# A change to a kernel

A Trainium2 kernel in Tile. Each change is traced through the code before it is run; then its result is given, and at the end why.

## The inputs

From the reference program:

~~~python
D_MODEL = 1024
BATCH = 1
SEQ = 1024
DEPTH = 1
CTX_LEN = 256
GRID_W = 64
ROPE_BASE = 10000.0
NORM_EPS = 1e-6
DA_HEADS = 4
DA_QK_DIM = 64
DA_V_DIM = 2 * DA_QK_DIM
DA_WIDTH = DA_HEADS * DA_V_DIM
Q_BLOCK = 128
GLA_HEADS = 4
GLA_K_DIM = 64
GLA_V_DIM = 128
GLA_WIDTH = GLA_HEADS * GLA_V_DIM
GLA_GATE_RANK = 16
GLA_GATE_TAU = 16.0
GLA_CHUNK = 64
MIX_WIDTH = DA_WIDTH + GLA_WIDTH
IN_PROJ_SIZES = (DA_HEADS * 2 * DA_QK_DIM, DA_HEADS * 2 * DA_QK_DIM, DA_WIDTH,
                 GLA_HEADS * GLA_K_DIM, GLA_HEADS * GLA_K_DIM, GLA_WIDTH, GLA_WIDTH,
                 GLA_GATE_RANK, GLA_GATE_RANK)
IN_PROJ_DIM = sum(IN_PROJ_SIZES)
N_GROUPS = 4
EXPERTS_PER_GROUP = 8
N_EXPERTS = N_GROUPS * EXPERTS_PER_GROUP
TOP_K = 2
EXPERT_HIDDEN = 512
DISPATCH_BLOCK = 128
kernel_name = "hymba_diffattn_gla_hiermoe_dit_block"
_drawn_inputs = setup_inputs
def setup_inputs(seed: int = 0) -> dict:
    key = jax.random.key(seed)
    ks = jax.random.split(key, 24)
    f32 = jnp.float32
    D = D_MODEL
    nrm = lambda k, shape, s: jax.random.normal(k, shape, f32) * s
    gain = lambda k, shape: 1.0 + 0.02 * jax.random.normal(k, shape, f32)
    return {
        "x": nrm(ks[0], (BATCH, SEQ, D), 1.0),
        "c": nrm(ks[1], (BATCH, D), 1.0),
        "ctx": nrm(ks[2], (BATCH, CTX_LEN, D), 1.0),
        "c_ctx": nrm(ks[3], (D,), 1.0),
        "w_ada": nrm(ks[4], (DEPTH, D, 6 * D), 0.5 * D ** -0.5),
        "b_ada": nrm(ks[5], (DEPTH, 6 * D), 0.02),
        "norm_mix_g": gain(ks[6], (DEPTH, D)),
        "norm_ffn_g": gain(ks[7], (DEPTH, D)),
        "w_in": nrm(ks[8], (DEPTH, D, IN_PROJ_DIM), D ** -0.5),
        "da_lambda": nrm(ks[9], (DEPTH, 4, DA_QK_DIM), 0.1),
        "da_subln_g": gain(ks[10], (DEPTH, DA_V_DIM)),
        "gla_gate_w2": nrm(ks[11], (DEPTH, 2, GLA_GATE_RANK, GLA_HEADS * GLA_K_DIM), GLA_GATE_RANK ** -0.5),
        "gla_gate_b": nrm(ks[12], (DEPTH, 2, GLA_HEADS * GLA_K_DIM), 0.1),
        "gla_norm_g": gain(ks[13], (DEPTH, GLA_V_DIM)),
        "w_out": nrm(ks[14], (DEPTH, MIX_WIDTH, D), MIX_WIDTH ** -0.5),
        "router_group_w": nrm(ks[15], (DEPTH, D, N_GROUPS), D ** -0.5),
        "router_group_b": nrm(ks[16], (DEPTH, N_GROUPS), 0.01),
        "router_expert_w": nrm(ks[17], (DEPTH, D, N_EXPERTS), D ** -0.5),
        "router_expert_b": nrm(ks[18], (DEPTH, N_EXPERTS), 0.01),
        "expert_w_gate": nrm(ks[19], (DEPTH, N_EXPERTS, D, EXPERT_HIDDEN), D ** -0.5),
        "expert_w_up": nrm(ks[20], (DEPTH, N_EXPERTS, D, EXPERT_HIDDEN), D ** -0.5),
        "expert_w_down": nrm(ks[21], (DEPTH, N_EXPERTS, EXPERT_HIDDEN, D), EXPERT_HIDDEN ** -0.5),
        "final_norm_g": gain(ks[22], (D,)),
    }
def setup_inputs(seed=0):
    import zlib
    import numpy as np
    out = dict(_drawn_inputs(seed))
    spreads = {}
    factors = {'norm_mix_g': 7.206,
     'norm_ffn_g': 5.058,
     'da_lambda': 8.0,
     'da_subln_g': 35.648,
     'gla_gate_b': 6.14,
     'gla_norm_g': 8.0,
     'router_group_b': 21.824,
     'router_expert_b': 21.643,
     'final_norm_g': 24.199}
    for name, (base, spread) in spreads.items():
        noise = np.random.default_rng([zlib.crc32(name.encode()), seed]).standard_normal(out[name].shape)
        drawn = base * np.exp(spread * noise) if base else spread * noise
        out[name] = jnp.asarray(drawn.astype(out[name].dtype))
    for name, factor in factors.items():
        out[name] = (out[name] * factor).astype(out[name].dtype)
    return out
~~~

## The kernel

This version passes the check below. Parts that the changes do not touch are left out, as marked.

~~~python
import math
import os
from collections import deque
from itertools import count, islice
from contextlib import ExitStack
import numpy as np
import concourse.bass as bass
import concourse.tile as tile
from concourse import mybir
from concourse._compat import with_exitstack
from concourse.masks import make_identity
F32 = mybir.dt.float32
# ... lines 13 to 19 left out
PSUM = bass.MemoryType.PSUM
DRAM = bass.MemoryType.DRAM
P = 128
D = 1024
KD = D // P
T = 1024
L = 256
NT = T // P
NL = L // P
NA = NT + NL
TA = T + L
EPS = 1e-6
DH = 4
GH = 4
NE = 32
HID = 512
RING, HB, NB = (1, 1, 6, 5, 2, 0), 4, 0
PARTS = 3
GROUPS = ((0, 3), (3, 5), (5, 8))
ORDER = [g * 8 + i for i in range(8) for g in range(4)]
NAT = 2
RAW = 1
LAST = 4
FIN = ((0, 1, 2), (3, 4, 5, 6, 7))
AGR = ((0, 4), (4, 4), (8, 2))
GPC = 512
ASTEPS = (("O0", 1), ("Q11", 1), ("C10", 2), ("L10", 2), ("C11", 2), ("L11", 2), ("E01", 1), ("T01", 2), ("M11", 1),
          ("T21", 2), ("C01", 2), ("C21", 2), ("L01", 2), ("S0", 1), ("E11", 1), ("Q00", 0), ("F", 3), ("V0", 2),
# ... lines 48 to 54 stand in the diff
LAM0 = 0.8 - 0.6 * math.exp(0.0)
UNITS = [("q", 256), ("klr", 288), ("v0", 256), ("v1", 256), ("r0", 256), ("r1", 256),
         ("dv0", 256), ("dv1", 256), ("d0", 256), ("d1", 256), ("d2", 256), ("d3", 256)]
UOFF, _o = {}, 0
for _n, _w in UNITS:
    UOFF[_n] = (_o, _w)
    _o += _w
def f32(ap):
    return ap.bitcast(F32)
@with_exitstack
def body(ctx, tc, io, out, dbg=None):
    nc = tc.nc
    dbg = dbg or (lambda *a: None)
    const = ctx.enter_context(tc.tile_pool(name="const", reuse_waits="tile", bufs=1))
    dram = ctx.enter_context(tc.tile_pool(name="dram", reuse_waits="tile", bufs=1, space=DRAM))
    ident = const.tile([P, P], F32, name="ident")
    make_identity(nc, ident)
    def load_const(name, shape, eng=nc.scalar, src=None):
        t = const.tile(shape, F32, name="c_" + name)
        eng.dma_start(t, io[name] if src is None else src)
        return t
    def row_bcast(ap, n):
        return bass.AP(tensor=ap.tensor, offset=ap.offset, ap=[[0, P], [1, n]])
# ... lines 78 to 96 left out
    class WeightRing:
        def __init__(self):
            wg = io["w_gate"].rearrange("e (p k) f -> e p k f", k=KD)
            wu = io["w_up"].rearrange("e (p k) f -> e p k f", k=KD)
            wd = io["w_down"].rearrange("e (p k) f -> e p k f", k=4)
            self.src, self.tiles, self.used, self.pools = [], [], 0, []
            def half(w, e, n):
                return [w[ORDER[e]][:, hf * n:hf * n + n] for hf in range(2)]
            self.src += half(wg, 0, 4)
# ... lines 106 to 115 stand in the diff
        def load(self, eng=nc.sync):
# ... lines 117 to 123 stand in the diff
                    t = [self.pools[RAW].tile([P, D], F32, name="raw_o", bufs=2) for _ in range(2)]
                    for j in range(2):
                        eng.dma_start(t[j].rearrange("p (k f) -> p k f", k=k // 2), src[:, j * k // 2:(j + 1) * k // 2])
                else:
                    t = self.buffer(i)
                    eng.dma_start(t.rearrange("p (k f) -> p k f", k=k), src)
                    t = [t[:, j * D:(j + 1) * D] for j in range(2)]
                self.tiles.append(t)
# ... lines 132 to 134 left out
        def rest(self):
            i = len(self.tiles)
            self.tiles.append(None)
            if i % sum(RING) == RAW:
                return [self.pools[RAW].tile([P, D], F32, name="raw_o", bufs=2) for _ in range(2)]
            return self.buffer(i).rearrange("p (t d) -> p t d", t=2)
        def add(self, pool, n, eng=nc.sync):
            self.pools += [pool] * n
            for _ in range(n):
                self.load(eng)
# ... lines 145 to 152 stand in the diff
    sub_g = load_const("sub_g", [P, 1])
    bcol = load_const("bcol", [P, 2, KD])
    ncol = load_const("ncol", [P, KD])
    ones = const.tile([P, 1], F32R, name="ones")
    nc.vector.memset(f32(ones), 1.0)
    dr_eP = [dram.tile([P, 512], F32, name=f"dr_eP{t}") for t in range(NT)]
# ... lines 159 to 162 left out
    dr_q = [[dram.tile([P, T], F32, name=f"dr_q{h}{s}") for s in range(2)] for h in range(DH)]
# ... lines 164 to 166 left out
    dr_h2 = dram.tile([T, D], F32, name="dr_h2")
    dr_x2 = dram.tile([T, D], F32, name="dr_x2")
    dr_gv = [dram.tile([P, 512], F32, name=f"dr_gv{t}") for t in range(NA)]
    dr_mix = [dram.tile([P, KD - 1, P], F32, name=f"dr_mix{t}") for t in range(NT)]
    class Weave:
# ... lines 172 to 175 left out
        def tick(self, dt):
# ... lines 177 to 179 left out
            while self.queue and len(self.active) < self.width:
                self.active.append([self.now, self.queue.popleft()])
            for a in list(self.active):
                if a[0] <= self.now:
                    d = next(a[1], None)
                    if d is None:
# ... lines 186 to 188 left out
        def drain(self):
            while self.active or self.queue or self.then and (self.then.active or self.then.queue):
                self.tick(1.0)
    ip = ExitStack()
    hp = ip.enter_context(tc.tile_pool(name="hp", reuse_waits="tile", bufs=1))
# ... lines 194 to 197 left out
    wp = ip.enter_context(tc.tile_pool(name="wp", reuse_waits="tile", bufs=1))
    pp = ip.enter_context(tc.tile_pool(name="pp", reuse_waits="tile", bufs=1, space=PSUM))
    def split_units():
        pieces = [(n, i) for n in UORDER for i in range(4)]
        raws = {}
        def load(j):
            if j < len(pieces):
                n, i = pieces[j]
                off, w = UOFF[n]
                raws[j] = wp.tile([P, 2 * 288], F32, name="wraw", bufs=3)[:, :2 * w]
                nc.sync.dma_start(raws[j], io["w_in"][:, KD * off + i * 2 * w:KD * off + (i + 1) * 2 * w])
# ... lines 209 to 211 left out
        for j, (n, i) in enumerate(pieces):
# ... lines 213 to 217 left out
            raw = raws.pop(j).rearrange("p (k w) -> p k w", w=w)
            nc.scalar.activation(hi, raw, AF.Copy)
# ... lines 220 to 223 left out
    wgen = split_units()
    ada = ip.enter_context(ExitStack())
    ap = ada.enter_context(tc.tile_pool(name="ada", reuse_waits="tile", bufs=1))
    wv = io["w_ada"].rearrange("(p k) j -> p k j", k=KD)
    xts, ssqs = {}, {}
    def tile_load(t):
        src = io["ctx"][t * P:(t + 1) * P] if t < NL else io["x"][(t - NL) * P:(t - NL + 1) * P]
        xts[t] = ap.tile([P, D], F32, name="xt", bufs=6)
        nc.sync.dma_start(xts[t], src)
# ... lines 233 to 237 left out
    def pair_scale(g):
        *_, r = rsqrt(ap, ssqs[g], 1.0 / D, [P, 2], f"n1{g % 2}")
        for i in range(2):
            t = 2 * g + i
            nc.scalar.activation(xts[t], xts[t], AF.Copy, scale=r[:, i:i + 1])
    def modulated(g, k, dst, src):
        c = 1 if 2 * g < NL else 0
        sc, sh = modT[:, 1, k, c:c + 1], modT[:, 0, k, c:c + 1]
        if g == 0 and k % 2 == 0:
            nc.scalar.activation(dst, src, AF.Identity, scale=sc, bias=sh)
        else:
            nc.vector.tensor_scalar(dst, src, sc, sh, op0=OP.mult, op1=OP.add)
    def pair_transpose(g, kp):
        pt = pp.tile([P, 2, 256], F32, name="t", bufs=DEL["T"])
        for j in range(2):
# ... lines 253 to 259 stand in the diff
    def pair_parts(g, kp, xm):
        ks, sl = slice(2 * kp, 2 * kp + 2), slice(2 * g * P, (2 * g + 2) * P)
        nc.scalar.activation(hThi[:, ks, sl], xm, AF.Copy)
        nc.vector.tensor_tensor(hTlo[:, ks, sl], xm, f32(hThi[:, ks, sl]), op=OP.subtract)
    def start_chain():
        ssq = ap.tile([P, 2], F32, name="ssq0", bufs=1)
# ... lines 266 to 270 left out
        for i, r in enumerate(rsqrt(ap, ssq, 1.0 / D, [P, 2], "n0")):
            if i in (4, 8):
                yield
        for t in range(2):
            nc.gpsimd.tensor_scalar(xts[t], xts[t], r[:, t:t + 1], 1.0, op0=OP.mult, op1=OP.mult)
        yield
# ... lines 277 to 296 stand in the diff
        nc.scalar.preload_act_table_set("natural_log_exp_and_others")
        sils = ap.tile([P, 4, KD], F32R, name="sils")
        nc.vector.tensor_copy(sils[:, :2], sil)
        nc.vector.tensor_tensor(sils[:, 2:], sil, f32(sils[:, :2]), op=OP.subtract)
        chain = start_chain()
        pss = [pp.tile([P, 512], F32, name="acc", bufs=DEL["ACC"]) for _ in range(DEL["ACC"])] + [
            pp.tile([P, 512], F32, name="g", bufs=DEL["G"]) for _ in range(4 - DEL["ACC"])]
        wts = []
        def ada_load():
            i = len(wts)
            if i < 2 * KD:
                wts.append(ap.tile([P, D], F32, name="wada", bufs=DEL["AW"]))
                nc.sync.dma_start(wts[i], wv[:, i // 2, i % 2 * D:(i % 2 + 1) * D])
        def ada_split(j):
            if j < 2 * KD:
                hi, lo = (ap.tile([P, D], F32R, name=n, bufs=DEL["AB"]) for n in ("wadh", "wadl"))
                nc.scalar.activation(hi, wts[j], AF.Copy)
                nc.vector.tensor_tensor(lo, wts[j], f32(hi), op=OP.subtract)
                parts[j] = hi, lo
        def ada_step(j):
            for i, w in enumerate(parts.pop(j)):
# ... lines 318 to 320 left out
        pt = pp.tile([P, 512], F32, name="g", bufs=DEL["G"])[:, :64].rearrange("p (s k v) -> p s k v", s=2, k=KD)
        def row(n):
            r = ap.tile([P, D], F32, name="wada", bufs=DEL["AW"])[:4, :512]
            if n % 2:
                nc.scalar.activation(r, pss[n][:4], AF.Copy)
            else:
                nc.vector.tensor_copy(r, pss[n][:4])
            for b in range(4):
                nc.tensor.transpose(pt[:, n // 2, n % 2 * 4 + b], r[:, b * P:(b + 1) * P], ident[:4, :4])
# ... lines 330 to 335 left out
        for j in range(2 * KD):
# ... lines 337 to 339 left out
            if j + 6 == 2 * KD:
                next(wgen)
                for t in range(2, 6):
                    tile_load(t)
            next(chain, 0)
            if j == 2 * KD - 1:
                for n in range(2):
                    row(n)
# ... lines 348 to 357 stand in the diff
                                       ncol[:, :, None].to_broadcast([P, KD, 2]), op0=OP.add, op1=OP.mult)
    dbg("modT", modT)
    def bform(n, t):
        w = UOFF[n][1]
        ps = pp.tile([P, 512], F32, name="acc", bufs=DEL["ACC"])
        ts = slice(t * P, (t + 1) * P)
        for k in range(KD):
            hi, lo = W[n][k // 4]
            mm3(ps[:, :w], ((hThi[:, k, ts], hTlo[:, k, ts]), (hi[:, k % 4], lo[:, k % 4])),
# ... lines 367 to 369 left out
        return ps
    def next_piece(i, n):
        n = max(n - DEL["NP"], 4)
        for _ in range(min(i * 4 // n, 4), min((i + 1) * 4 // n, 4)):
            next(wgen, 0)
    def gvalue(i, t):
        while normed[0] <= t // 2:
            side.tick(0.5)
        ps = bform(f"v{i}", t)
        gvs = wp.tile([P, 256], F32, name="gvs", bufs=2)
        nc.scalar.activation(gvs, ps[:, :256], AF.Copy)
# ... lines 381 to 390 stand in the diff
        pair_scale(1)
        for g in range(1, NA // 2):
            side.add(pair_chain(g))
        for t0, t1 in ((0, 2), (2, 4), (4, NA)):
            for i in range(2):
                for t in range(t0, t1):
                    gvalue(i, t)
                    if (t0, i) == (0, 0):
                        next(wgen)
                        next(wgen)
# ... lines 401 to 406 stand in the diff
    gla = ExitStack()
    gl = gla.enter_context(tc.tile_pool(name="gl", side="right", reuse_waits="tile", bufs=1))
    sall = gl.tile([P, NA, GH, P], F32, name="sall")
    el = gl.tile([P, GH, NA, 2], F32, name="el")
    e12 = gl.tile([P, GH, NA], F32, name="e12")
    bord = list(range(NL - 1, -1, -1)) + list(range(NA - 1, NL - 1, -1))
    done = dict(klr=0, rec=0)
    p1s = ExitStack()
    sp = p1s.enter_context(tc.tile_pool(name="p1", reuse_waits="tile", bufs=2))
# ... lines 416 to 418 left out
    def klr_chain(t, kk, st):
        gv = sp.tile([P, 512], F32, name="gv")
        nc.sync.dma_start(gv, dr_gv[t])
        yield DEL["k0"]
        pt = pp.tile([P, 512], F32, name="t", bufs=DEL["T"])
        nc.tensor.transpose(pt[:98, :P], f32(st), ident)
        lrT = sp.tile([98, P], F32R, name="lrT")
        nc.scalar.activation(lrT, pt[:98, :P], AF.Copy)
        yield DEL["k1"]
        z = pp.tile([P, 512], F32, name="g", bufs=DEL["G"])
# ... lines 429 to 434 left out
        yield DEL["ln"]
# ... lines 436 to 438 left out
        nc.scalar.activation(mh, m, AF.Copy)
        yield DEL["k7"]
        nc.vector.tensor_tensor(ml, m, f32(mh), op=OP.subtract)
        yield DEL["k3"]
        nc.tensor.matmul(sums_ps[:20], hmR[:, t], mh, start=(t == 0), stop=False)
        nc.tensor.matmul(sums_ps[:20], hmR[:, t], ml, start=False, stop=(t == NA - 1))
        b = pp.tile([P, GH, 2, 64], F32, name="g", bufs=DEL["G"])
# ... lines 446 to 455 left out
        yield DEL["k6"]
        kb = kk.rearrange("p (h c) -> p h c", h=GH)[:, :, None, :].to_broadcast([P, GH, 2, 64])
        nc.vector.tensor_tensor(ki, ki, kb, op=OP.mult)
        yield DEL["k4"]
        ds = pp.tile([P, GH, P], F32, name="g", bufs=DEL["G"])
# ... lines 461 to 464 left out
        if t >= NL:
            yield DEL["k5"]
            pt = pp.tile([P, 512], F32, name="t", bufs=DEL["T"])
# ... lines 468 to 470 left out
            nc.scalar.activation(kiT, pt, AF.Copy)
            nc.sync.dma_start(dr_kT[t - NL], kiT)
        done["klr"] += 1
    def recurrence():
        while done["klr"] < NA:
            yield DEL["r0"]
        srow = sp.tile([20, 512], F32, name="m")
        nc.vector.tensor_copy(srow, sums_ps[:20])
        yield DEL["r1"]
        pt = pp.tile([P, 512], F32, name="t", bufs=DEL["T"])
# ... lines 481 to 490 left out
        for i in range(NA - 1):
            for d, order in ((0, ford), (1, bord)):
# ... lines 493 to 497 left out
                if prev is not None:
                    eng.tensor_tensor(sall[rows_, cur], sall[rows_, cur], sall[rows_, prev], op=OP.add)
                eng.tensor_tensor(sall[rows_, cur], sall[rows_, cur], e_b, op=OP.mult)
            yield DEL["r2"]
        done["rec"] = 1
    def ada_rest():
        ws = []
        def load():
# ... lines 506 to 512 stand in the diff
        def finish(j):
            acc = accs.pop(j)
            brow = sp.tile([1, 512], F32, name="brow", bufs=1)
            nc.scalar.dma_start(brow, io["b_rest"][:, j * 512:(j + 1) * 512])
# ... lines 517 to 523 stand in the diff
            nc.tensor.matmul(ps[:1], ones, ah, start=True, stop=False)
            nc.tensor.matmul(ps[:1], ones, al, start=False, stop=True)
            nc.vector.tensor_tensor(brow, ps[:1], brow, op=OP.add)
            nc.sync.dma_start(dr_mod[:, j * 512:(j + 1) * 512], brow)
            if j // 2 in (1, 2):
                c0 = j % 2 * 512
                orow = sp.tile([P, 512], F32, name="ah", bufs=1)[:1]
                src, dst = brow.rearrange("o (c k) -> o c k", k=KD), orow.rearrange("o (k c) -> o c k", k=KD)
                if j // 2 == 1:
                    nc.vector.tensor_copy(dst, src)
                else:
                    gain = sp.tile([P, 512], F32, name="al", bufs=1)[:1]
                    nc.scalar.dma_start(gain, io["ffn_g"][:, c0:c0 + 512])
                    yield DEL["ar2"]
                    nc.vector.scalar_tensor_tensor(dst, src, 1.0, gain.rearrange("o (c k) -> o c k", k=KD),
# ... lines 539 to 541 left out
        for j in range(8):
            acc = sp.tile([P, 512], F32, name="aacc", bufs=2)
            accs[j] = acc
            for k in range(KD):
                w = ws[j * KD + k]
# ... lines 547 to 552 left out
                yield DEL["ar"]
                if k == 4 and j:
                    yield from finish(j - 1)
        yield DEL["ar1"]
        yield from finish(7)
    def query_chain(t, qd):
        yield DEL["q0"]
        pt = pp.tile([P, 512], F32, name="t", bufs=DEL["T"])
# ... lines 561 to 563 left out
        nc.scalar.activation(qT, pt, AF.Copy)
        nc.sync.dma_start(dr_qT[t], qT)
    late = Weave(4)
    side = Weave(DEL["w2"], late)
    with tc.manual_schedule(engines=COMPUTE):
        raw = sp.tile([P, 512], F32, name="m")[:98]
        nc.scalar.dma_start(raw, io["gate_raw"])
        gate_m = sp.tile([98, 1], F32, name="gate_m", bufs=1)
        nc.scalar.dma_start(gate_m, io["gate_m"])
# ... lines 573 to 576 left out
        nc.scalar.dma_start(raw[:, :256], io["tri"].rearrange("p a b -> p (a b)"))
        nc.scalar.dma_start(raw[:, 256:456], io["hmask"].rearrange("p a b -> p (a b)"))
        nc.vector.tensor_copy(triR.rearrange("p a b -> p (a b)"), raw[:, :256])
        nc.vector.tensor_copy(hmR.rearrange("p a b -> p (a b)"), raw[:, 256:456])
        sums_ps = pp.tile([P, 512], F32, name="sums", bufs=1)
        side.add(ada_rest())
        for t in range(NA):
            ps = bform("klr", t)
            while t - done["klr"] >= 3:
                side.tick(0.5)
            kk = sp.tile([P, 256], F32, name="kk", bufs=3)
            nc.scalar.activation(kk, ps[:, :256], AF.Copy)
# ... lines 589 to 595 stand in the diff
            side.add(klr_chain(t, kk, st))
            side.tick(0.6)
            next_piece(t, NA)
        side.add(recurrence())
        for i in range(2):
            for t in range(NT):
                ps = bform(f"r{i}", NL + t)
                gs = sp.tile([P, 256], F32, name="gs", bufs=4)
                nc.scalar.activation(gs, ps[:, :256], AF.Exp, scale=-1.0)
                nc.scalar.activation(gs, gs, AF.Ln, bias=1.0)
                nc.scalar.activation(gs, gs, AF.Exp, scale=-1.0)
                def gate(t=t, i=i, gs=gs, ps=ps):
                    yield DEL["gs"]
                    nc.vector.tensor_tensor(gs, gs, ps[:, :256], op=OP.mult)
                    nc.sync.dma_start(dr_gs[t][:, i * 256:(i + 1) * 256], gs)
                late.add(gate())
# ... lines 612 to 614 left out
        for t in range(NT):
            eP = sp.tile([P, 512], F32, name="eP")
            nc.sync.dma_start(eP, dr_eP[t])
            ps = bform("q", NL + t)
            qd = sp.tile([P, GH, 2, 64], F32, name="ki")
            qb = ps[:, :256].rearrange("p (h c) -> p h c", h=GH)[:, :, None, :].to_broadcast([P, GH, 2, 64])
# ... lines 621 to 625 left out
    p1s.close()
    dbg("sall", sall)
    gp = gla.enter_context(tc.tile_pool(name="gp", side="right", reuse_waits="tile", bufs=2))
# ... lines 629 to 631 left out
    sp2 = ip.enter_context(tc.tile_pool(name="p2", reuse_waits="tile", bufs=2))
    rope = sp2.tile([P, 2, T], F32, name="rope", bufs=1)
    def output_chain(t):
# ... lines 635 to 641 left out
        gs = gp.tile([P, 512], F32, name="gs")
        nc.sync.dma_start(gs, dr_gs[t])
# ... lines 644 to 649 left out
        yield DEL["o0"] + (DEL["o00"] if t == 0 else 0.0)
        for hb in range(2):
            sc = pp.tile([P, 2, 2, P], F32, name="g", bufs=DEL["G"])
# ... lines 653 to 655 left out
            yield DEL["o6"]
# ... lines 657 to 685 left out
        pt = pp.tile([P, 512], F32, name="t", bufs=DEL["T"])
# ... lines 687 to 697 left out
    def evacuate(h, qk, c0, cn, ps):
# ... lines 699 to 701 left out
        src = ps[:, :cn]
        if c0:
# ... lines 704 to 710 left out
            src = t1
            yield DEL["e0"]
        nc.scalar.activation(hi, src, AF.Copy, scale=sc)
        yield DEL["e1"]
        nc.vector.scalar_tensor_tensor(lo, src, sc, f32(hi), op0=OP.mult, op1=OP.subtract)
# ... lines 716 to 719 left out
    def unit_d(h):
# ... lines 721 to 724 left out
        for i, (qk, c0, cn) in enumerate(chunks):
            ps = pp.tile([P, 512], F32, name="acc", bufs=DEL["ACC"])
            cs = slice(c0, c0 + cn)
            for k in range(KD):
                hi, lo = W[f"d{h}"][k // 4]
                ws = slice(qk * P, (qk + 1) * P)
# ... lines 731 to 737 left out
    with tc.manual_schedule(engines=COMPUTE):
# ... lines 739 to 745 left out
        for i in range(2):
            for t in range(NA):
                ps = bform(f"dv{i}", t)
# ... lines 749 to 761 left out
    rwp = ring_pool.enter_context(tc.tile_pool(name="rwp", side="right", reuse_waits="tile", bufs=1))
# ... lines 763 to 778 left out
    ring_a = ring_pool.enter_context(tc.tile_pool(name="ring_a", side="right", reuse_waits="tile", bufs=1))
    hs = ExitStack()
    hp_ = [hs.enter_context(tc.tile_pool(name="head0", side="right", reuse_waits="tile", bufs=1))]
# ... lines 782 to 790 left out
    with tc.manual_schedule(engines=COMPUTE):
        first = [load_qk(0, m) for m in range(2)]
# ... lines 793 to 797 left out
    rows_p = ctx.enter_context(tc.tile_pool(name="rows", reuse_waits="tile", bufs=1))
    gt1, gt2, A, B = [rows_p.tile([P, D], F32, name=n) for n in ("r_gt1", "r_gt2", "r_A", "r_B")]
    hp_.append(hs.enter_context(tc.tile_pool(name="head1", side="right", reuse_waits="tile", bufs=1)))
# ... lines 801 to 806 left out
    before = rows_p.tile([P, P], BF16, name="before")
# ... lines 808 to 818 left out
    pp = aps.enter_context(tc.tile_pool(name="at_ps", reuse_waits="tile", bufs=1, space=PSUM))
    for i in range(2):
        pp.tile([P, 4, P], F32, name="w", bufs=2)
    for i in range(2):
        pp.tile([P, TA], F32, name=f"S{i}")
    scores = count()
    def score_tile():
        return pp.tile([P, TA], F32, name=f"S{next(scores) % 2 ^ 1}")
    mixs, ys = {}, {}
    def split_w_out():
        raws = []
        def load():
            j = len(raws)
            if j < KD:
                raws.append(rawp.tile([P, D], F32, name="raw_o", bufs=2))
                r0 = (j + GH) % KD * P
# ... lines 835 to 865 left out
    with tc.tile_pool(name="at1", reuse_waits="tile", bufs=1) as a1, tc.tile_pool(name="at2", reuse_waits="tile", bufs=2) as a2:
        HS = {}
# ... lines 868 to 877 left out
                         on=a2.tile([P, NT, P], F32, name="on"),
# ... lines 879 to 883 left out
        def qk(n, m):
            h, qt = divmod(n, NT)
            st = HS[h]
# ... lines 887 to 889 left out
            S = PT[n]["S"][m] = score_tile()
# ... lines 891 to 937 left out
        def values(q, seg):
            st = HS[q * 2 // NT]
# ... lines 940 to 958 left out
        def norms(q):
            h, qp = divmod(q, NT // 2)
            st = HS[h]
# ... lines 962 to 966 left out
        def finish(h):
            st = HS.pop(h)
# ... lines 969 to 987 left out
        NP = DH * NT // 2
# ... lines 989 to 997 left out
                    mx = a2.tile([P, TA], F32, name="p1", bufs=2)[:, :(KD - 1) * P].rearrange("p (k c) -> p k c", c=P)
# ... lines 999 to 1055 left out
        rawp = ring_pool.enter_context(tc.tile_pool(name="raw", side="right", reuse_waits="tile", bufs=1))
        wsp = wo.enter_context(tc.tile_pool(name="wsplit", side="right", reuse_waits="tile", bufs=1))
# ... lines 1058 to 1066 left out
    ring_m = ctx.enter_context(tc.tile_pool(name="ring_m", reuse_waits="tile", bufs=1))
    fin = ctx.enter_context(tc.tile_pool(name="fin", reuse_waits="tile", bufs=1))
# ... lines 1069 to 1073 left out
    wp = [fin.tile([P, 2, NT], F32R, name=f"wp{k}") for k in range(2)]
    nx = fin.tile([P, 2], I32, name="nx")
    rts, ops = ExitStack(), ExitStack()
    rt = rts.enter_context(tc.tile_pool(name="rt", reuse_waits="tile", bufs=1))
    lg = rt.tile([P, NT, 36], F32, name="lg")
    S = fin.tile([P, NT + 1, NE], BF16, name="S")
# ... lines 1080 to 1085 left out
    def route(g):
# ... lines 1087 to 1089 left out
        last = t1 == NT
# ... lines 1091 to 1125 left out
        nc.tensor.matmul(pos, before, Es, start=True, stop=False)
# ... lines 1127 to 1164 left out
        dv, w1, w2 = [til(x, [], pool=fin) for x in ("dv", "w1", "w2")]
# ... lines 1166 to 1219 left out
    o2 = o2s.enter_context(tc.tile_pool(name="op", reuse_waits="tile", bufs=2))
# ... lines 1221 to 1239 left out
        pt = w0.tile([P, 512], F32, name="w")
# ... lines 1241 to 1254 left out
        pt = w0.tile([P, 512], F32, name="w")
        nc.tensor.matmul(pt[:, :36], one, cr, start=True, stop=True)
        nc.vector.tensor_tensor(rb, pt[:, :36], rb, op=OP.add)
    def norm_chain(t):
        last = t == NT - 1
# ... lines 1260 to 1308 left out
        for g, (_, t1) in enumerate(GROUPS):
# ... lines 1310 to 1331 left out
    with tc.manual_schedule():
# ... lines 1333 to 1337 left out
        for _ in mix_chain(2):
# ... lines 1339 to 1344 left out
        y0, w0, rp, y1, w1 = [ops.enter_context(tc.tile_pool(name=n, reuse_waits="tile", bufs=1, space=PSUM))
# ... lines 1346 to 1353 left out
        for t in range(2, NT):
# ... lines 1355 to 1370 left out
            if t in (3, 4):
                weights.add(ring_m, (RING[2] - DEL["rm"] + t - 3) // 2)
        wo.close()
        xgp = ring_pool.enter_context(tc.tile_pool(name="xgp", side="right", reuse_waits="tile", bufs=1))
        xgb = [xgp.tile([P, D], F32, name=f"xg{i}") for i in range(3)]
        ring_b = ring_pool.enter_context(tc.tile_pool(name="ring_b", side="right", reuse_waits="tile", bufs=1))
        weights.add(ring_b, RING[3])
        while side.active or side.queue:
            side.tick(DEL["dr"])
        for _ in route(len(GROUPS) - 1):
            pass
    o2s.close()
    rts.close()
    ops.close()
# ... lines 1385 to 1388 left out
    with tc.tile_pool(name="ring_c", reuse_waits="tile", bufs=1) as ring_c, \
            tc.tile_pool(name="ex", reuse_waits="tile", bufs=2) as ex, \
            tc.tile_pool(name="ex_ps", reuse_waits="tile", bufs=2, space=PSUM) as pp:
        XH, HT = {}, {}
        def scatter(y, idx):
            return nc.gpsimd.indirect_dma_start(out=dr_x2, out_offset=bass.IndirectOffsetOnAxis(ap=idx, axis=0),
                                                in_=y, in_offset=None, bounds_check=T - 1, oob_is_err=False,
                                                       compute_op=OP.add)
        def gather(e):
            o = ORDER[e]
            nc.gpsimd.indirect_dma_start(out=xgb[e % 3], out_offset=None, in_=dr_h2,
                                         in_offset=bass.IndirectOffsetOnAxis(ap=tok[:, o:o + 1], axis=0),
                                         bounds_check=T - 1, oob_is_err=False)
        def tokens(e):
            xg = xgb[e % 3]
            xh = ex.tile([P, KD, P], F32R, name="xh", bufs=1)
            xl = ex.tile([P, KD, P], F32R, name="xl", bufs=1)
            XH[e] = (xh, xl)
            for hb in range(2):
                pt = pp.tile([P, 4, P], F32, name="t")
                for b in range(4):
                    nc.tensor.transpose(pt[:, b], xg[:, (hb * 4 + b) * P:(hb * 4 + b + 1) * P], ident)
                hs = slice(hb * 4, hb * 4 + 4)
                nc.scalar.activation(xh[:, hs], pt, AF.Copy)
                nc.vector.tensor_tensor(xl[:, hs], pt, f32(xh[:, hs]), op=OP.subtract)
        def halves(raw):
            hi, lo = [ex.tile([P, D], F32R, name=n, bufs=HB) for n in ("hi", "lo")]
            nc.scalar.activation(hi, raw, AF.Copy)
            nc.vector.tensor_tensor(lo, raw, f32(hi), op=OP.subtract)
            return [(hi[:, c * 512:(c + 1) * 512], lo[:, c * 512:(c + 1) * 512]) for c in range(2)]
        def split():
            return [part for raw in next(weights) for part in halves(raw)]
        def up(ps, e, kk, part):
            xh, xl = XH[e]
            mm3(ps, ((xh[:, kk], xl[:, kk]), part), kk == 0, kk == KD - 1)
        def activate(e, g, u):
            sg = ex.tile([P, HID], F32, name="sg", bufs=1)
            nc.scalar.activation(sg, g, AF.Silu)
            hh = HT[e] = ex.tile([P, HID], F32, name="hh", bufs=1)
            nc.vector.tensor_tensor(hh.rearrange("p (k c) -> p c k", k=4), sg.rearrange("p (c k) -> p c k", k=4),
                                    u.rearrange("p (c k) -> p c k", k=4), op=OP.mult)
        def hidden(e):
            hh = HT[e]
            pt = pp.tile([P, 4, P], F32, name="t")
# ... lines 1433 to 1443 stand in the diff
            HT[e] = th, tl, tf
        def down_split():
            ws = next(weights) + next(weights)
            return ws, [halves(w) for w in ws[:PARTS]]
        def down(e, ws, parts):
            th, tl, tf = HT.pop(e)
            y = Y[e] = pp.tile([P, 2, 512], F32, name="y")
            for kk in (*range(PARTS, 4), *range(PARTS)):
                for n in range(2):
                    start, stop = kk == PARTS % 4, kk == PARTS - 1
                    if kk < PARTS:
                        mm3(y[:, n], ((th[:, kk], tl[:, kk]), parts[kk][n]), start, stop)
# ... lines 1456 to 1468 stand in the diff
            o = ORDER[e]
            ye = Z[e] = result(e)
            nc.vector.scalar_tensor_tensor(ye, Y.pop(e).rearrange("p a b -> p (a b)"), wsl[:, o:o + 1], gt2,
                                           op0=OP.mult, op1=OP.mult)
            if e >= NE - LAST:
                nc.vector.tensor_tensor(XL[e], ye, XL[e], op=OP.add)
                return
            s = scatter(ye, tok[:, o:o + 1]).ins
            for other in scats[-3:]:
                tc.declare_no_dep(s, other, reason="tokens of another group")
            for same in scats[-4:-3] or stores:
                after(s, same)
            scats.append(s)
        Y, Z, XL, outs = {}, {}, {}, []
        def rows(e, tile):
            XL[e] = tile
            s = nc.gpsimd.indirect_dma_start(
                out=tile, out_offset=None, in_=dr_x2,
                in_offset=bass.IndirectOffsetOnAxis(ap=tok[:, ORDER[e]:ORDER[e] + 1], axis=0),
                bounds_check=T - 1, oob_is_err=False).ins
            for i, other in enumerate(scats):
                if i % 4 != e % 4:
                    tc.declare_no_dep(s, other, reason="tokens of another group")
            after(s, scats[e - 4])
# ... lines 1493 to 1498 left out
        weights.tokens = bulk_load
        ssq = fin.tile([P, NT + LAST], F32, name="ssq_f")
        def square(src, c):
            nc.scalar.activation(jk, src, AF.Square, accum_out=ssq[:, c:c + 1])
        def bulk_square(b):
            for i in range(2):
                square(xf[b][:, i], 2 * b + i)
        def bulk_store(b, r):
            for i in range(2):
                t = 2 * b + i
                V.scalar_tensor_tensor(xf[b][:, i], xf[b][:, i], r[:, i:i + 1], fg, op0=OP.mult, op1=OP.mult)
                outs.append(nc.sync.dma_start(out[t * P:(t + 1) * P], xf[b][:, i]).ins)
        def inverse(c, n):
            *_, r = rsqrt(ex, ssq[:, c:c + n], 1.0 / D, [P, n], f"n3{n}")
            return r
        rowed = []
        def rows_out(e, r):
            V.scalar_tensor_tensor(XL[e], XL[e], r, fg, op0=OP.mult, op1=OP.mult)
            o = ORDER[e]
            s = nc.gpsimd.indirect_dma_start(out=out, out_offset=bass.IndirectOffsetOnAxis(ap=tok[:, o:o + 1], axis=0),
                                             in_=XL[e], in_offset=None, bounds_check=T - 1, oob_is_err=False).ins
            for other in outs:
                after(s, other)
            for other in rowed:
                tc.declare_no_dep(s, other, reason="tokens of another group")
            rowed.append(s)
        with tc.manual_schedule():
            for e in range(3):
                gather(e)
            weights.add(ring_b, RING[4] - NB, nc.gpsimd)
            weights.add(ring_c, RING[5], nc.gpsimd)
            gate = split() + split()
            tokens(0)
            shared.insert(1, pp.tile([P, 2, 512], F32, name="y").rearrange("p a b -> p (a b)"))
            routes = counts()
            for e in range(NE):
                last = e == NE - 1
# ... lines 1536 to 1582 stand in the diff
            o, ps, xl = ORDER[NE - 1], Y.pop(NE - 1), XL[NE - 1]
            Z[NE - 1] = z
            zs = ex.tile([P, 2], F32, name="zs", bufs=1)
            rows_out(NE - LAST, r[:, 0:1])
            for n in range(2):
                c = slice(n * 512, n * 512 + 512)
                V.scalar_tensor_tensor(z[:, c], ps[n], wsl[:, o:o + 1], gt2[:, c], op0=OP.mult, op1=OP.mult)
                V.tensor_tensor(xl[:, c], z[:, c], xl[:, c], op=OP.add)
                nc.scalar.activation(jk[:, c], xl[:, c], AF.Square, accum_out=zs[:, n:n + 1])
            for n in range(1, LAST - 1):
                rows_out(NE - LAST + n, r[:, n:n + 1])
            V.tensor_tensor(ssq[:, NT + LAST - 1:], zs[:, :1], zs[:, 1:], op=OP.add)
            rows_out(NE - 1, inverse(NT + LAST - 1, 1))
    n_extra = nc.values_load(nx[0:1, 0:1], min_val=0, max_val=16,
                             skip_runtime_bounds_check_because="the counts sum to 2048")
    again = nc.values_load(nx[0:1, 1:2], min_val=0, max_val=1, skip_runtime_bounds_check_because="it is a flag")
    n_extra = nc.values_load(nx[0:1, 0:1], min_val=0, max_val=16,
                             skip_runtime_bounds_check_because="the counts sum to 2048")
    again = nc.values_load(nx[0:1, 1:2], min_val=0, max_val=1, skip_runtime_bounds_check_because="it is a flag")
    with tc.For_i(0, again, 1):
        with tc.tile_pool(name="ov", reuse_waits="tile", bufs=1) as ov, \
                tc.tile_pool(name="ov_ps", reuse_waits="tile", bufs=1, space=PSUM) as op_:
            def til(name, shape, dt=F32):
                return ov.tile([P] + list(shape), dt, name="ov" + name)
            with tc.For_i(0, n_extra, 1) as it:
# ... lines 1608 to 1671 left out
                for i, nm in enumerate(("w_gate", "w_up")):
                    for hf in range(2):
                        w = til("wt", [4, 512])
                        src = io[nm].rearrange("e (p k) f -> e p k f", k=KD)
# ... lines 1676 to 1690 left out
                for hf in range(2):
                    w = til("wt", [2, 1024])
                    src = io["w_down"].rearrange("e (p k) f -> e p k f", k=4)
# ... lines 1694 to 1704 left out
        with tc.tile_pool(name="fn", reuse_waits="tile", bufs=1) as fn:
# ... lines 1706 to 1709 left out
            fg = fn.tile([P, D], F32, name="fg")
# ... lines 1711 to 1723 left out
def layout(inputs):
# ... lines 1725 to 1742 left out
    w2, gb = a["gla_gate_w2"][0], a["gla_gate_b"][0]
# ... lines 1744 to 1769 left out
    for p in range(P):
        ax, hf, f = (p % 64) // 32, (p % 32) // 16, p % 16
# ... lines 1772 to 1787 left out
def kernel(**inputs):
# ... lines 1789 to 1792 left out
    arrays, io = {}, {}
    for name, a in layout(inputs).items():
        arrays[f"in_{name}_dram"] = a
        io[name] = nc.dram_tensor(f"in_{name}_dram", a.shape, mybir.dt.from_np(a.dtype), kind="ExternalInput").ap()
# ... lines 1797 to 1801 left out
~~~

## The check

Each version is built for the chip and then run in the instruction-level simulator with its race detector on. The run must end, and the outputs must be finite and agree with the reference within bounds. A version can fail by a data race, a semaphore race, a deadlock, NaN or inf, wrong values, a read of memory that it has not written, or a refusal by the build. The simulator fills memory that was never written with NaN and refuses most reads of bytes that still belong to an earlier tile. Tile gives a tile its slot at its first write; tiles of one tag take their slots in the order in which the code first writes them, while other ready work may be reordered; a deadlock over slots is found when the kernel is built.

## Change 1, to the kernel above

~~~diff
--- before.py
+++ after.py
@@ -48,7 +48,7 @@
           ("M00", 0), ("Q10", 0), ("N", 3), ("T00", 1), ("V1", 2), ("K1", 1), ("E00", 0), ("C00", 1), ("O1", 1),
           ("V2", 2), ("V3", 2), ("M10", 0), ("E10", 0), ("Q01", 0), ("L00", 1), ("S1", 1), ("OE", 2), ("T20", 1),
           ("C20", 1), ("K0", 0), ("T10", 1), ("M01", 0), ("T11", 1))
-DEL = {'dr': 0.89, 'g1': 3.34, 'c0': 1.1, 'c1': 9.3, 'g0': 0.45, 'm0': 5.54, 'n0': 2.7, 'n1': 3.57, 'n2': 0.28, 'n3': 2.7, 'o00': 12.61, 'rm': 4, 'k6': 0.1, 'k7': 0.65, 'o6': 0.2, 'o7': 1.06, 'gs': 0.72, 'e0': 5.89, 'e1': 3.24, 'NP': 6, 'ACC': 3, 'G': 2, 'T': 2, 'p0': 7.8, 'p1': 0.84, 'p2': 0.56, 'k0': 1.66, 'k1': 0.84, 'k3': 1.5, 'k4': 1.27, 'k5': 0.1, 'r0': 0.84, 'r1': 0.85, 'r2': 5.86, 'q0': 3.72, 'o0': 0.52, 'o1': 0.55, 'o2': 3.04, 'o3': 1.18, 'o4': 0.1, 'o5': 3.24, 'ln': 1.63, 'ar': 1.15, 'ar1': 0.91, 'ar2': 1.84, 'w1': 2, 'w2': 5, 'w3': 1, 'AW': 6, 'AB': 2, 'pf': 2.55, 'pg': 1.05, 'ph': 0.6}
+DEL = {'dr': 0.89, 'g1': 3.34, 'c0': 1.1, 'c1': 9.3, 'g0': 0.45, 'm0': 5.54, 'n0': 2.7, 'n1': 3.57, 'n2': 0.28, 'n3': 2.7, 'o00': 12.61, 'rm': 4, 'k6': 0.1, 'k7': 0.65, 'o6': 0.2, 'o7': 1.06, 'gs': 0.72, 'e0': 5.89, 'e1': 3.24, 'NP': 6, 'ACC': 3, 'G': 2, 'T': 2, 'p0': 7.8, 'p1': 0.84, 'p2': 0.56, 'k0': 1.66, 'k1': 0.84, 'k3': 1.5, 'k4': 1.27, 'k5': 0.1, 'r0': 0.84, 'r1': 0.85, 'r2': 5.86, 'q0': 3.72, 'o0': 0.52, 'o1': 0.55, 'o2': 3.04, 'o3': 1.18, 'o4': 0.1, 'o5': 3.24, 'ln': 1.63, 'ar': 1.15, 'ar1': 0.91, 'ar2': 1.84, 'w1': 2, 'w2': 5, 'w3': 1, 'AW': 6, 'pe': 6.5, 'AB': 2, 'pf': 2.55, 'pg': 1.05, 'ph': 0.6}
 COMPUTE = {mybir.EngineType.PE, mybir.EngineType.Activation, mybir.EngineType.DVE, mybir.EngineType.Pool}
 UORDER = ("v0", "v1", "klr", "r0", "r1", "q", "dv0", "dv1", "d0", "d1", "d2", "d3")
 EARLY = "QMEKSO"
@@ -106,10 +106,11 @@
             for e in range(NE):
                 self.src += half(wu, e, 4)
                 if e == NE - 1:
-                    self.first = len(self.src)
-                    self.src += [None] * (NT // 2)
+                    self.src += [None] * (NT // 4)
                 if e:
                     self.src += half(wd, e - 1, 2)
+                if e == NE - 1:
+                    self.src += [None] * (NT // 4)
                 if e + 1 < NE:
                     self.src += half(wg, e + 1, 4)
             self.src += half(wd, NE - 1, 2)
@@ -117,7 +118,7 @@
             i = len(self.tiles)
             if i < len(self.src) and self.src[i] is None:
                 self.tiles.append(self.buffer(i).rearrange("p (t d) -> p t d", t=2))
-                self.tokens(self.tiles[i], i - self.first)
+                self.tokens(self.tiles[i], self.src[:i].count(None))
             elif i < len(self.src):
                 src, k = self.src[i], self.src[i].shape[1]
                 if i % sum(RING) == RAW:
@@ -145,8 +146,8 @@
         def __next__(self):
             if self.used:
                 self.load()
-            if self.src[self.used] is None:
-                self.used += NT // 2
+            while self.src[self.used] is None:
+                self.used += 1
             self.used += 1
             return self.tiles[self.used - 1]
     gla_g = load_const("gla_g", [P, 1])
@@ -253,7 +254,7 @@
             for t in range(2):
                 k = 2 * kp + j
                 nc.tensor.transpose(pt[:, j, t * P:(t + 1) * P], xts[2 * g + t][:, k * P:(k + 1) * P], ident)
-        xm = ap.tile([P, 2, 256], F32, name="xm", bufs=2)
+        xm = ap.tile([P, 2, 256], F32, name="xm", bufs=4)
         for j in range(2):
             modulated(g, 2 * kp + j, xm[:, j], pt[:, j])
         return xm
@@ -277,20 +278,28 @@
     normed = [1]
     def pair_chain(g):
         if g > 1:
+            if g == 2:
+                yield DEL["pe"]
             for t in (2 * g, 2 * g + 1):
                 tile_square(t)
             pair_scale(g)
             yield DEL["p0"]
+        else:
+            yield DEL["pf"]
+        xm = pair_transpose(g, 0)
         for kp in range(KD // 2):
-            xm = pair_transpose(g, kp)
             yield DEL["p1" if g > 1 else "ph"]
+            nxt = pair_transpose(g, kp + 1) if kp < KD // 2 - 1 else None
             pair_parts(g, kp, xm)
+            xm = nxt
             yield DEL["p2" if g > 1 else "pg"]
         for t in (2 * g + 6, 2 * g + 7):
             if t < NA:
                 tile_load(t)
         normed[0] = g + 1
-    with tc.manual_schedule():
+    first = ip.enter_context(ExitStack())
+    first.enter_context(tc.manual_schedule())
+    if True:
         cs = ap.tile([P, 2, KD], F32, name="cs")
         nc.sync.dma_start(cs, io["c2"])
         nc.scalar.activation(sil, cs, AF.Silu)
@@ -348,10 +357,12 @@
                 next(wgen)
         for _ in chain:
             pass
+        for n in range(2, 4):
+            row(n)
+        for _ in range(2):
+            next(wgen)
         for t in (2, 3):
             tile_square(t)
-        for n in range(2, 4):
-            row(n)
         nc.vector.tensor_tensor(modT, pt[:, :, :, :2], bcol[:, :, :, None].to_broadcast([P, 2, KD, 2]), op=OP.add)
         nc.vector.tensor_tensor(modT, pt[:, :, :, 2:], modT, op=OP.add)
         nc.vector.scalar_tensor_tensor(modT[:, 1], modT[:, 1], 1.0,
@@ -381,10 +392,13 @@
         nc.sync.dma_start(dr_gv[t][:, i * 256:(i + 1) * 256], gvs)
         side.tick(0.35)
     side = Weave(DEL["w1"])
-    with tc.manual_schedule(engines=COMPUTE):
+    if True:
+        xm = pair_transpose(0, 0)
         for kp in range(KD // 2):
-            pair_parts(0, kp, pair_transpose(0, kp))
-            if kp < KD // 2 - 1:
+            nxt = pair_transpose(0, kp + 1) if kp < KD // 2 - 1 else None
+            pair_parts(0, kp, xm)
+            xm = nxt
+            if kp == 1:
                 next(wgen)
         for t in (6, 7):
             tile_load(t)
@@ -401,6 +415,7 @@
                     elif (t0, i) == (4, 1):
                         next_piece(t - t0, t1 - t0)
         side.drain()
+    first.close()
     ada.close()
     dbg("hThi", f32(hThi))
     dbg("hTlo", f32(hTlo))
@@ -506,7 +521,7 @@
             i = len(ws)
             if i < 8 * KD:
                 ws.append(sp.tile([P, 512], F32, name="aw", bufs=3))
-                nc.gpsimd.dma_start(ws[i], wv[:, i % KD, 2048 + i // KD * 512:2048 + (i // KD + 1) * 512])
+                nc.sync.dma_start(ws[i], wv[:, i % KD, 2048 + i // KD * 512:2048 + (i // KD + 1) * 512])
         for _ in range(3):
             load()
         accs = {}
@@ -517,7 +532,6 @@
             ah = sp.tile([P, 512], F32R, name="ah", bufs=1)
             al = sp.tile([P, 512], F32R, name="al", bufs=1)
             nc.scalar.activation(ah, acc, AF.Copy)
-            yield DEL["ar2"]
             nc.vector.tensor_tensor(al, acc, f32(ah), op=OP.subtract)
             yield DEL["ar2"]
             ps = pp.tile([P, 512], F32, name="t", bufs=DEL["T"])
@@ -589,7 +603,7 @@
             if t == 0:
                 nc.scalar.preload_act_table_set("natural_log_exp_and_others")
             st = sp.tile([P, 98], F32R, name="st", bufs=3)
-            nc.vector.memset(f32(st[:, 96:98]), 1.0)
+            nc.gpsimd.memset(f32(st[:, 96:98]), 1.0)
             nc.scalar.activation(st[:, 0:32], ps[:, 256:288], AF.Copy)
             nc.scalar.activation(st[:, 64:96], ps[:, 256:288], AF.Copy)
             nc.vector.tensor_tensor(st[:, 32:64], ps[:, 256:288], f32(st[:, 0:32]), op=OP.subtract)
@@ -1433,11 +1447,17 @@
             for k in range(4):
                 nc.tensor.transpose(pt[:, k], hh[:, k * P:(k + 1) * P], ident)
             if e == NE - 1:
-                HT[e] = ex.tile([P, 4, P], F32, name="hh", bufs=1)
-                nc.scalar.activation(HT[e], pt, AF.Copy)
+                th = ex.tile([P, 4, P], F32, name="hh", bufs=1)
+                nc.scalar.activation(th, pt, AF.Copy)
+                HT[e] = [th[:, k] for k in range(4)]
                 return
             th, tl = [ex.tile([P, PARTS, P], F32R, name=n, bufs=1) for n in ("th", "tl")]
             tf = ex.tile([P, 4 - PARTS, P], F32, name="tf", bufs=1)
+            if e == NE - 2:
+                nc.scalar.activation(f32(th), pt[:, :PARTS], AF.Copy)
+                nc.scalar.activation(tf, pt[:, PARTS:], AF.Copy)
+                HT[e] = [f32(th[:, k]) for k in range(PARTS)] + [tf[:, k] for k in range(4 - PARTS)]
+                return
             nc.scalar.activation(th, pt[:, :PARTS], AF.Copy)
             nc.vector.tensor_tensor(tl, pt[:, :PARTS], f32(th), op=OP.subtract)
             nc.scalar.activation(tf, pt[:, PARTS:], AF.Copy)
@@ -1456,13 +1476,17 @@
                     else:
                         nc.tensor.matmul(y[:, n], tf[:, kk - PARTS], ws[kk][:, n * 512:(n + 1) * 512], start=start,
                                          stop=stop)
-        def down_last():
-            th = HT.pop(NE - 1)
-            ps = Y[NE - 1] = [pp.tile([P, 512], F32, name=n, bufs=1) for n in "gu"]
+        def down_full(e):
+            th = HT.pop(e)
+            if e == NE - 1:
+                ps = Y[e] = [pp.tile([P, 512], F32, name=n, bufs=1) for n in "gu"]
+            else:
+                y = Y[e] = pp.tile([P, 2, 512], F32, name="y")
+                ps = [y[:, n] for n in range(2)]
             ws = next(weights) + next(weights)
             for n in range(2):
                 for kk in range(4):
-                    nc.tensor.matmul(ps[n], th[:, kk], ws[kk][:, n * 512:(n + 1) * 512], start=(kk == 0), stop=(kk == 3))
+                    nc.tensor.matmul(ps[n], th[kk], ws[kk][:, n * 512:(n + 1) * 512], start=(kk == 0), stop=(kk == 3))
         def result(e):
             return rows_p.tile([P, D], F32, name=("r_A", "r_B", "r_gt1")[e % 3])
         def give(e):
@@ -1536,47 +1560,51 @@
                 g, u = [pp.tile([P, 512], F32, name=n, bufs=1) for n in "gu"]
                 for kk in range(KD):
                     up(g, e, kk, gate[kk])
-                if e > 1:
+                if 1 < e < NE - 1:
                     give(e - 2)
                 for hf in range(2):
                     for k, part in enumerate(split()):
                         up(u, e, hf * 4 + k, part)
                         next(routes, 0)
-                    if last:
-                        bulk_square(2 + hf)
+                if last:
+                    break
                 if e:
                     low = down_split()
                 activate(e, g, u)
-                if last:
-                    nc.scalar.preload_act_table_set("natural_log_exp_and_others")
-                    r = inverse(0, NT)
-                    for b in range(2):
-                        bulk_store(b, r[:, 2 * b:2 * b + 2])
-                if not last:
-                    tokens(e + 1)
-                    if e + 3 < NE:
-                        gather(e + 3)
-                    if e >= NE - LAST:
-                        rows(e, xgb[(e + 1) % 3])
+                tokens(e + 1)
+                if e + 3 < NE:
+                    gather(e + 3)
+                if e >= NE - LAST:
+                    rows(e, xgb[(e + 1) % 3])
                 if e == NE - 2:
                     fg, x31 = weights.rest()
-                    nc.sync.dma_start(fg, row_bcast(io["final_g"], D))
+                    nc.scalar.dma_start(fg, row_bcast(io["final_g"], D))
                     rows(NE - 1, x31)
                 if e:
                     down(e - 1, *low)
                 if e == NE - 2:
                     spare = weights.rest()
                     z, jk = spare[:, 0], spare[:, 1]
-                if not last:
-                    gate = split() + split()
-                if e == NE - 2:
-                    bulk_square(0)
-                    bulk_square(1)
+                gate = split() + split()
                 hidden(e)
+            give(NE - 3)
+            activate(NE - 1, g, u)
+            bulk_square(0)
+            nc.scalar.preload_act_table_set("natural_log_exp_and_others")
+            r = inverse(0, 2)
+            bulk_square(1)
+            hidden(NE - 1)
+            bulk_store(0, r)
+            down_full(NE - 2)
+            r = inverse(2, 2)
+            bulk_store(1, r)
+            for b in range(2, 4):
+                bulk_square(b)
             give(NE - 2)
-            down_last()
-            for b in range(2, NT // 2):
-                bulk_store(b, r[:, 2 * b:2 * b + 2])
+            r = inverse(4, 4)
+            down_full(NE - 1)
+            for b in range(2, 4):
+                bulk_store(b, r[:, 2 * b - 4:2 * b - 2])
             for e in range(NE - LAST, NE - 1):
                 square(XL[e], NT + e - NE + LAST)
             r = inverse(NT, LAST - 1)
~~~

### Trace

1. Hunks in order.
- `DEL` gains `'pe': 6.5`.
- `WeightRing` source list: four `None` entries become two after the last `wu` and two after `wd[30]`. `load` numbers them by `count(None)`, and `__next__` skips them with a `while`.
- `xm` goes from `bufs=2` to `bufs=4`. `pair_chain` transposes one step ahead.
- One `manual_schedule()` named `first` spans the ada part and the v0/v1 part, so SP order is fixed there too.
- `row(2)`, `row(3)` and two `next(wgen)` move earlier. The kp loop calls `next(wgen)` only at kp 1.
- `aw` loads move from gpsimd to sync, one yield in `finish` goes, and the `st` memset moves to gpsimd.
- `hidden` returns lists for e = 30 and 31. `down_last` becomes `down_full`.
- The tail is rebuilt, and `fg` loads on the scalar queue.

2. Ring indices. `RING` sums to 15. The source holds 2 (wg0), 4 for e=0 and 6 each for e=1..30, so 186 entries come before wu31. Then wu31 = 186,187; None = 188,189; wd30 = 190,191; None = 192,193; wd31 = 194,195. The length is 196, as before. Modulo 15 the Nones are 8, 9, 12, 13, so none meets `RAW` = 1. `count(None)` gives 0, 1, 2, 3 at those indices, so `b` is right, and `self.first` has no other printed reader (lines 132 to 134 are left out).

3. When are the bulk tiles loaded, and are the scatters already issued? Next number n (n ≥ 2) loads index n+13. Iterations 0 to 28 plus the first gate use 174 nexts, so 188 and 189 load at nexts 175 and 176, in `split()` of e=29. `give(27)` stands before that split, and 27 is the last expert that scatters (`NE - LAST` = 28). So all 28 scatters are in `scats` before either load. Indices 192 and 193 load at nexts 179 and 180, the gate split of e=29, which is later still. The body of `bulk_load` is left out, but it is called with nothing issued later that it would need.

4. Do slot reuses point at tiles already read? Index 192 reuses 177, which is the second wd28 piece; `down(28, *low)` is written before that gate split. Index 193 reuses 178, split at next 179. At e=30 the first `rest()` comes after 184 nexts: the loads have reached 196, and 196 % 15 = 1 gives the two `raw_o` tiles that `fg, x31` unpack. Its predecessor 181 was split in `up` of e=30. The second `rest()` is 197, reusing 182, a wd29 piece whose matmuls `down(29)` has issued. Later calls of `load` find i ≥ 196 and do nothing.

5. Consumption at the tail. After wu31 `used` is 188; the `while` moves it to 190, and `down_full(30)` takes 190 and 191. At 192 it moves to 194, and `down_full(31)` takes 194 and 195. Each call gets four [128,1024] pieces, `ws[kk]` matching k = 4. The order of calls matches the order of the source.

6. `HT` shapes. `hidden(29)` still stores a triple, popped by `down(29)` during e=30 before `hidden(30)` writes `th` and `tf`. At e=30 `f32(th)` is written as fp32 and read as `f32(th[:, k])`, so matmul operands are fp32 on both sides with no rounding lost. `tl` is made but never written at e=30; the passing code also makes tiles never written, such as the bare `pp.tile([P, 4, P], F32, name="w", bufs=2)`, and nothing reads this one. At e=31 `hh` is re-made after its transposes, before the copy.

7. PSUM in the tail: y holds 2 slots of 2 banks, t 2, g 1, u 1, so eight banks. `give(29)` pops Y[29] before `down_full(30)` asks for y. `down_full(31)` takes g and u after `activate(31, g, u)` has read them. Each output half `y[:, n]` is 512 fp32, one bank with its own `start`, so no group clears another's bits, which by the Trainium skill's PSUM page reach over a whole bank and the written quadrants.

8. Norm columns. `bulk_square(0)` fills ssq 0:2, then `inverse(0, 2)`; `bulk_square(1)` fills 2:4, then `inverse(2, 2)`; b=2,3 fill 4:8, then `inverse(4, 4)` with slices 0:2 and 2:4. `bulk_store(0, r)` reads the first r before the second inverse reuses tag `n32`. Silu of e=31 is before the table preload. `z` and `jk` come from `spare`, set at e=30. All eight stores are in `outs` before the first `rows_out`, whose `after(s, other)` covers them.

9. `fg` on the ACT queue: the DMA waits for the readers of tile 181, which precede it on ACT and DVE. It is plain fp32, so the HWDGE queue is legal. No cycle appears.

10. Front part, piece counts. Removed: the calls at kp 0 and 2. Added: two before `tile_square`. The total before `bform("v0", 0)` is unchanged. With SP now in program order, `tile_load` of 6 and 7 needs xt slots of tiles 0 and 1, whose last transposes are issued in the loop just above; `pair_chain(1)` loads 8 and 9 after all its transposes. For their data, stores of `gvs` wait only for an earlier ACT copy. How far `load(j)` runs ahead is left out, but the full schedule already covered `wgen` in the ada part.

11. Can four `xm` slots lock? One chain has two alive: `nxt` is made, then `pair_parts` reads the old one. Chain 1 ends near 2.55 + 4×1.65 = 9.15 ticks, before chain 2 first transposes near 6.5 + 7.8 = 14.3. Chain 3 transposes from about 17 while chain 2 runs to about 19.9. From the making of one `xm` to its read about 1.4 passes; in it the same chain makes one more and the other chain one or two. That is at most three newer tiles, so the fifth tile is not needed before the first is read. Order of `normed` also holds: 2 ends before 3. The growth is 2 × 2048 = 4096 bytes in a pool whose neighbours are partly left out, so no total can be formed.

12. `aw` on sync is fp32 to fp32, with three slots tracked by Tile. In `finish`, `al` follows `ah` directly, and its read of `ah` is a tracked dependency. The gpsimd memset writes `st[:, 96:98]`, SBUF, columns 96 and 97, disjoint from the 0:96 writes, and the transpose reads all 98 after them. The slot is free because `t - done["klr"] >= 3` holds the fourth back.

13. Weighing: no fault found. The riskiest new access is the second pair of bulk loads, shifted to indices 192 and 193; `give(e - 2)` ahead of the splits at e=29 and the `while` skip close it. Remaining doubt lies in SBUF space and the hidden `bulk_load`. The forecast is a pass.

Verdict before the run: it passes the check (chance of passing: 83 in 100).

### Result

The version passed the check.

## Why change 1 passed

A near version deadlocked:

~~~text
DeadlockException: Deadlock detected!
Tile wraw_1138 (needed by I-1139, InstDMACopy from kernel.py::209) is waiting for a slot of tag 'wraw' (without tag= or offset=, a tile's tag is its name) of pool 'wp' (bufs=3); all of that tag's slots are held by wraw_518, wraw_570, wraw_574.
Tile xm_838 (needed by I-839, InstTensorScalarPtr from kernel.py::250) is waiting for a slot of tag 'xm' (without tag= or offset=, a tile's tag is its name) of pool 'ada' (bufs=2); all of that tag's slots are held by xm_807, xm_821.
[cut]
~~~

From that version to this one:

~~~diff
--- before.py
+++ after.py
@@ -255,5 +255,5 @@
                 k = 2 * kp + j
                 nc.tensor.transpose(pt[:, j, t * P:(t + 1) * P], xts[2 * g + t][:, k * P:(k + 1) * P], ident)
-        xm = ap.tile([P, 2, 256], F32, name="xm", bufs=2)
+        xm = ap.tile([P, 2, 256], F32, name="xm", bufs=4)
         for j in range(2):
             modulated(g, 2 * kp + j, xm[:, j], pt[:, j])
@@ -299,5 +299,5 @@
         normed[0] = g + 1
     first = ip.enter_context(ExitStack())
-    first.enter_context(tc.manual_schedule(engines=COMPUTE))
+    first.enter_context(tc.manual_schedule())
     if True:
         cs = ap.tile([P, 2, KD], F32, name="cs")
~~~

The easiest place to break is the early transpose in `pair_chain`. It writes `nxt = pair_transpose(g, kp + 1)` before `pair_parts(g, kp, xm)`, so each chain holds two `xm` tiles for a moment. `side = Weave(DEL["w1"])` lets two chains be active. By the printed delays chain 3 begins its transposes near 16.95, while chain 2 runs from 14.3 to 19.9.

With two slots, each chain can hold one tile, and the third is then written ahead of the reads that would free a slot. DVE keeps the written order, and the subtract in `pair_parts` stands behind that write. This fits the message: `xm_838` waits while `xm_807` and `xm_821` hold both slots. The first write of an `xm` for pair 0 is a ScalarE activation, so I-839, an `InstTensorScalarPtr`, belongs to a later pair. Which chains held the two tiles is likely, not named. `bufs=4` covers both chains, two tiles each.

The message also shows `wraw_1138` waiting for three held slots. Likely its releasing splits stand behind the stalled compute. `first.enter_context(tc.manual_schedule())` also fixes the order of the SP loads. The run changed both lines at once, so it does not show whether either alone suffices. The rule, slots taken at first write and tag order kept, is the checker's.

The trace in hindsight. The forecast was right. Step 11 decided it: one chain has two `xm` alive, and chains 2 and 3 overlap. Its figures recount: 9.15, 14.3, about 17 and 19.9, and 4096 bytes of growth. Step 10 saw that SP order becomes fixed, but rested the piece lookahead on left-out lines, and it did not name a wait for `wraw` slots.

Step 13 did rank another place as the riskiest; the near version's message points to `xm` and `wraw`. The pass settles the doubt about SBUF space for the simulator's build and the doubt about the unseen loads there. It settles nothing about the chip.

To carry over. When a pipelined helper makes its next tile before reading the current one, multiply the tiles alive per chain by the chains that can overlap and compare with `bufs`; check too which queues `manual_schedule` keeps in order.
